# A change to a kernel

A Trainium2 kernel in Tile. Each change is traced through the code before it is run; then its result is given, and at the end why.

## The inputs

From the reference program:

~~~python
D_MODEL = 1024
BATCH = 1
SEQ = 2048
DEPTH = 1
DEC_BATCH = 1
DEC_SEQ = 32
PAST_LEN = 1024
CHUNK = 64
BAND_CHUNKS = 8
WINDOW_A = BAND_CHUNKS * CHUNK
H_A = 8
HD_A = 64
MAX_REL = 128
H_B = 4
DK_B = 64
DV_B = 128
GK_RANK = 16
GK_NORM = 16.0
GLA_BLOCK = 16
D_FF = 2816
CONV_W = 3
EPS = 1e-6
NEG_INF = -1e30
W_A = H_A * HD_A
W_BK = H_B * DK_B
W_BV = H_B * DV_B
IN_SIZES = (W_A, W_A, W_A, W_BK, W_BK, W_BV, W_BV, GK_RANK, D_MODEL, D_MODEL)
D_IN = 3 * W_A + 2 * W_BK + 2 * W_BV + GK_RANK + 2 * D_MODEL
kernel_name = 'hybrid_chunkband_gla_convffn_step'
_drawn_inputs = setup_inputs
def setup_inputs(seed: int = 0) -> dict:
    key = jax.random.key(seed)
    ks = jax.random.split(key, 26)
    kv_rows = min(WINDOW_A, PAST_LEN)
    def nrm(k, shape, scale):
        return jax.random.normal(k, shape, jnp.float32) * scale
    return {
        'x_prompt': nrm(ks[0], (BATCH, SEQ, D_MODEL), 1.0),
        'x_sample': nrm(ks[1], (DEC_BATCH, DEC_SEQ, D_MODEL), 1.0),
        'cache_k_a': nrm(ks[2], (DEPTH, DEC_BATCH, kv_rows, H_A, HD_A), 1.0),
        'cache_v_a': nrm(ks[3], (DEPTH, DEC_BATCH, kv_rows, H_A, HD_A), 1.0),
        'state_gla': nrm(ks[4], (DEPTH, DEC_BATCH, H_B, DK_B, DV_B), 1.0),
        'state_conv': nrm(ks[5], (DEPTH, DEC_BATCH, CONV_W - 1, 2 * D_FF), 1.0),
        'c_prompt': nrm(ks[6], (BATCH, D_MODEL), 1.0),
        'c_sample': nrm(ks[7], (DEC_BATCH, D_MODEL), 1.0),
        'w_ada': nrm(ks[8], (DEPTH, D_MODEL, 6 * D_MODEL), 0.5 * D_MODEL ** -0.5),
        'b_ada': nrm(ks[9], (DEPTH, 6 * D_MODEL), 0.01),
        'g_pre_mix': 1.0 + nrm(ks[10], (DEPTH, D_MODEL), 0.05),
        'g_post_mix': 1.0 + nrm(ks[11], (DEPTH, D_MODEL), 0.05),
        'g_pre_ffn': 1.0 + nrm(ks[12], (DEPTH, D_MODEL), 0.05),
        'g_post_ffn': 1.0 + nrm(ks[13], (DEPTH, D_MODEL), 0.05),
        'w_in': nrm(ks[14], (DEPTH, D_MODEL, D_IN), D_MODEL ** -0.5),
        'w_gk2': nrm(ks[15], (DEPTH, GK_RANK, W_BK), GK_RANK ** -0.5),
        'b_gk': nrm(ks[16], (DEPTH, W_BK), 0.1),
        'rel_bias': nrm(ks[17], (DEPTH, H_A, 2 * MAX_REL + 1), 0.5),
        'g_gla': 1.0 + nrm(ks[18], (DEPTH, DV_B), 0.05),
        'w_br_a': nrm(ks[19], (DEPTH, W_A, D_MODEL), W_A ** -0.5),
        'w_br_b': nrm(ks[20], (DEPTH, W_BV, D_MODEL), W_BV ** -0.5),
        'w_out': nrm(ks[21], (DEPTH, D_MODEL, D_MODEL), D_MODEL ** -0.5),
        'w_up': nrm(ks[22], (DEPTH, D_MODEL, 2 * D_FF), D_MODEL ** -0.5),
        'w_dw': nrm(ks[23], (DEPTH, CONV_W, 2 * D_FF), CONV_W ** -0.5),
        'b_dw': nrm(ks[24], (DEPTH, 2 * D_FF), 0.01),
        'w_down': nrm(ks[25], (DEPTH, D_FF, D_MODEL), D_FF ** -0.5),
    }
def setup_inputs(seed=0):
    import zlib
    import numpy as np
    out = dict(_drawn_inputs(seed))
    spreads = {}
    factors = {'g_post_mix': 4.072, 'g_post_ffn': 3.934, 'rel_bias': 3.326, 'g_gla': 3.955, 'b_dw': 8.0}
    for name, (base, spread) in spreads.items():
        noise = np.random.default_rng([zlib.crc32(name.encode()), seed]).standard_normal(out[name].shape)
        drawn = base * np.exp(spread * noise) if base else spread * noise
        out[name] = __import__('jax').numpy.asarray(drawn.astype(out[name].dtype))
    for name, factor in factors.items():
        out[name] = (out[name] * factor).astype(out[name].dtype)
    return out
~~~

## The kernel

This version passes the check below. Parts that the changes do not touch are left out, as marked.

~~~python
from contextlib import ExitStack
import numpy as np
import concourse.bass as bass
import concourse.tile as tile
from concourse import mybir
from concourse.masks import make_identity
from concourse._compat import with_exitstack
F32 = mybir.dt.float32
F32R = mybir.dt.float32r
U8 = mybir.dt.uint8
AF = mybir.ActivationFunctionType
OP = mybir.AluOpType
AX = mybir.AxisListType
PSUM = bass.MemoryType.PSUM
DRAM = bass.MemoryType.DRAM
D = 1024
KD = 8
TP, TS = 2048, 32
T = TP + TS
NT = 17
HA, HD = 8, 64
FF = 2816
MF = 22
EPS = 1e-6
NEG = -1e30
NCOL = 1552
NB = 416
ND = 260
# ... lines 29 to 31 left out
def dap(ap, offset, dims):
    return bass.AP(tensor=ap.tensor, offset=ap.offset + offset, ap=dims)
def f32(ap):
    return ap.bitcast(F32)
# ... lines 36 to 43 left out
def encoder_step(ctx: ExitStack, tc: tile.TileContext, I, O):
    nc = tc.nc
    def pool(st, name, bufs=1, **kw):
        return st.enter_context(tc.tile_pool(name=name, bufs=bufs, reuse_waits="tile", **kw))
    def split(hi, lo, src, keep=False):
        i = nc.scalar.activation(hi, src, AF.Copy)
        if keep:
            tc.keep_in_program_order(i)
        nc.vector.tensor_sub(lo, src, f32(hi))
    def mm3(out, terms, first=True, last=True):
        n = len(terms)
        for i, (ah, al, bh, bl) in enumerate(terms):
            nc.tensor.matmul(out, ah, bh, start=first and i == 0, stop=False)
            nc.tensor.matmul(out, ah, bl, start=False, stop=False)
            nc.tensor.matmul(out, al, bh, start=False, stop=last and i == n - 1)
    ctx.enter_context(tc.manual_schedule(engines={mybir.EngineType.PE}))
    consts = pool(ctx, "consts")
    dram = ctx.enter_context(tc.tile_pool(name="dram", bufs=1, space=DRAM))
    ident = consts.tile([128, 128], F32, name="ident")
    make_identity(nc, ident)
    eps = consts.tile([128, 1], F32, name="eps")
# ... lines 65 to 67 left out
    ones = consts.tile([128, 128], F32R, name="ones")
    nc.vector.tensor_copy(ones, onef)
    mod = consts.tile([128, 6, KD, 2], F32, name="mod")
# ... lines 71 to 75 left out
    nc.sync.dma_start(bada, I["b_ada"])
    nc.sync.dma_start(gch, I["g_ch"])
    nc.scalar.activation(sc, ct, AF.Sigmoid)
    nc.vector.tensor_mul(sc, sc, ct)
    def ln_exp_table():
        tc.keep_in_program_order(nc.scalar.preload_act_table_set("natural_log_exp_and_others"))
    qs = dram.tile([HA, 128, T], F32, name="qs")
    ks = dram.tile([HA, 128, T], F32, name="ks")
    qbT = dram.tile([256, T], F32, name="qbT")
    kbT = dram.tile([256, T], F32, name="kbT")
    sgT = dram.tile([2048, T], F32, name="sgT")
    vn = dram.tile([T, NCOL], F32, name="vn")
    nbD = dram.tile([HA, 128, 256], F32, name="nbD")
    modD = dram.tile([2, 4 * D], F32, name="modD")
    yaT = dram.tile([512, T], F32, name="yaT")
    ybT = dram.tile([512, T], F32, name="ybT")
    mbT = dram.tile([D, T], F32, name="mbT")
# ... lines 93 to 99 stand in the diff
        nc.vector.tensor_add(m, src, bada[:, v, ks_].unsqueeze(2).to_broadcast([128, n, 2]))
        g = {1: 0, 2: 1, 4: 2, 5: 3}.get(v)
        if g is not None:
            gg = gch[:, g, ks_].unsqueeze(2).to_broadcast([128, n, 2])
            nc.vector.scalar_tensor_tensor(m, m, 1.0 if v in (1, 4) else 0.0, gg, op0=OP.add, op1=OP.mult)
    def rstd_bcast(pl, pps, tag, s, n, w, bufs=1):
        sh = pl.tile([128, w], F32R, name="sh", tag="sh")
        sl = pl.tile([128, w], F32R, name="sl", tag="sl")
        split(sh[:, :n], sl[:, :n], s)
        def finish():
            p = pps.tile([128, 512], F32, name="pst", tag=tag)
            nc.tensor.matmul(p[:, :n], ones, sh[:, :n], start=True, stop=False)
            nc.tensor.matmul(p[:, :n], ones, sl[:, :n], start=False, stop=True)
            r0 = pl.tile([128, w], F32, name="rst0", tag="sh")
            t = pl.tile([128, w], F32, name="rstt", tag="sl")
            r = pl.tile([128, w], F32, name="rstd", tag="rstd", bufs=bufs)
            nc.scalar.activation(r0[:, :n], p[:, :n], AF.Ln, bias=eps, scale=1.0 / D)
            nc.scalar.activation(r0[:, :n], r0[:, :n], AF.Exp, scale=-0.5)
            nc.vector.scalar_tensor_tensor(t[:, :n], p[:, :n], D * EPS, r0[:, :n], op0=OP.add, op1=OP.mult)
            nc.vector.scalar_tensor_tensor(t[:, :n], t[:, :n], -0.5 / D, r0[:, :n], op0=OP.mult, op1=OP.mult)
            nc.vector.scalar_tensor_tensor(r[:, :n], t[:, :n], 1.5, r0[:, :n], op0=OP.add, op1=OP.mult)
            return r[:, :n]
        return finish
# ... lines 123 to 132 left out
    def w_pieces(wp, c0, n, w, kp, wr=2):
        hi = wp.tile([128, KD, w], F32R, name="wh", tag="wh")
        lo = wp.tile([128, KD, w], F32R, name="wl", tag="wl")
        def piece(kk):
            raw = wp.tile([128, kp, w], F32, name="wr", tag="wr", bufs=wr)
# ... lines 138 to 140 left out
        return (hi, lo), [lambda kk=kk: piece(kk) for kk in range(0, KD, kp)]
    def load_w(wp, c0, n, w, kp, wr=2):
# ... lines 143 to 147 left out
        cols = slice(NB * b, NB * b + NB)
# ... lines 149 to 180 left out
    NH = 208
    late_w = {}
    with ExitStack() as st:
# ... lines 184 to 197 left out
        XK = {}
        POOL = {2: (1, 3, 5, 7)}
        def prep_load(hb, q_=nc.sync):
# ... lines 201 to 206 left out
            sq = pp.tile([128, 2, NH], F32, name="sq", tag="sq", bufs=2)
# ... lines 208 to 261 left out
        first = [("Q", 1536), ("K", 1792)]
        w0, steps = zip(*[w_pieces(wp, c0, 256, 272, 2, 2) for _, c0 in first])
        def wave(b, ks_, ps, chunks=range(4)):
# ... lines 265 to 268 left out
            return [psx.tile([128, 512], F32, name="px", tag="px") for _ in range(4)]
# ... lines 270 to 278 left out
        r0 = fin0()
# ... lines 280 to 283 left out
        ps = wave_tiles()
# ... lines 285 to 331 left out
        f3 = fins.pop(3)()
# ... lines 333 to 394 left out
            acc = wa.tile([128, 2, 512], F32, name="acc", tag="acc")
# ... lines 396 to 445 left out
        def side():
            yield from bias_tables()
            for blk in range(4, 12):
                yield from mod_late(blk)
            yield
            yield from mod_turn()
        side_ = side()
        n_chunks = [(512, 2048), (768, 2304), (1024, 2560), (1280, 2816), (0, 1024), (256, 1280)]
        for x, (c0, w0_) in enumerate(n_chunks):
# ... lines 455 to 470 left out
        for x, (kind, c, c0) in enumerate(chunks):
# ... lines 472 to 485 left out
        for _ in range(n):
# ... lines 487 to 512 left out
        at = gp.tile([128, 2, 2, 128], F32, name="att")
# ... lines 514 to 547 left out
            ah = gp.tile([128, 256], F32R, name="ah", tag="ah")
            al = gp.tile([128, 256], F32R, name="al", tag="al")
# ... lines 550 to 611 left out
            po = pO.tile([128, 4, 128], F32, name="po", tag="po")
# ... lines 613 to 662 left out
        def step(gen):
            if gen is not None:
                next(gen, None)
# ... lines 666 to 700 left out
    SEG = 348
    W = SEG + 2
# ... lines 703 to 706 left out
        for x, (src, r0) in enumerate(((sgT, 128 * m), (mbT, 128 * m))):
# ... lines 708 to 718 left out
        return hi, lo, [gates_of(dp, b, m) for m in range(3)]
    with ExitStack() as st:
# ... lines 721 to 726 left out
        psY = pool(att_st, "psY", space=PSUM)
# ... lines 728 to 818 left out
            q2 = at_.tile([128, 256], F32R, name="q2", tag="q2", bufs=3)
# ... lines 820 to 859 left out
            py = psY.tile([128, 256], F32, name="py", tag="py")
# ... lines 861 to 894 left out
            ya = at_.tile([64, 256], F32, name="ya", tag="ya", bufs=2)
# ... lines 896 to 903 left out
        fA, fB = [[x.rearrange("p k t -> p (k t)") for x in h] for h in (hA, hB)]
# ... lines 905 to 998 left out
        for x, (h, g) in enumerate(units):
# ... lines 1000 to 1008 left out
            events.sort(key=lambda e: e[0])
            for _, gen in events:
                if gen is not None:
                    next(gen, None)
            for _ in cur:
                pass
        att_st.close()
        pX = pool(ctx, "mhl", side="right")
        mhl = pX.tile([128, 12 * W], F32R, name="mhl", tag="mhl")
        mh, ml = area(mhl, 0, KD, ND), area(mhl, KD * ND, KD, ND)
        fp0 = pool(ctx, "ff0", side="right")
        s1 = ctx.enter_context(ExitStack())
        dp = pool(s1, "dD1", side="right")
# ... lines 1022 to 1030 stand in the diff
    def last_weights():
        raws = []
        for k in range(4, KD):
            if k % 2 == 0:
                raw = d3.tile([128, KD, ND], F32, name="wq", tag="oD", bufs=2).rearrange("p k n -> p (k n)")
            raws.append(raw[:, D * (k % 2):D * (k % 2) + D])
            nc.sync.dma_start(raws[-1], I["w_out"][128 * k:128 * k + 128, :])
        for k in range(4, KD):
            for c in range(0, D, 256):
                split(wo_[0][k][:, c:c + 256], wo_[1][k][:, c:c + 256], raws[k - 4][:, c:c + 256])
                yield
    def merge(b, loads, step, each=lambda m: None):
        hi, lo, sgs = loads
        for m in range(KD):
            ms = slice(128 * m, 128 * m + 128)
            each(m)
# ... lines 1047 to 1055 stand in the diff
            nc.scalar.activation(mh[:, m], sg[:, 0], AF.Copy, scale=0.5)
# ... lines 1057 to 1063 stand in the diff
        def mms(p, m, ks_):
            ms = slice(128 * m, 128 * m + 128)
            mm3(p[:, :ND], [(wo_[0][k][:, ms], wo_[1][k][:, ms], mh[:, k], ml[:, k]) for k in ks_],
                first=ks_[0] == 0, last=ks_[-1] == KD - 1)
        head = [psY.tile([128, 512], F32, name="po", tag="po") for _ in range(3)]
        for k in range(KD - 1):
            next(rest, None)
            for m, p in enumerate(head):
                mms(p, m, [k])
        for m in range(KD):
            if m < 3:
                p = head[m]
                mms(p, m, [KD - 1])
            else:
                p = psY.tile([128, 512], F32, name="po", tag="po")
                mms(p, m, range(KD))
            nc.scalar.copy(o[:, m], p[:, :ND])
            if m == 0:
                nc.scalar.activation(sa, p[:, :ND], AF.Square)
            else:
                sq = d3.tile([128, ND], F32, name="sqD", tag="sqD", bufs=2)
                nc.scalar.activation(sq, p[:, :ND], AF.Square)
                nc.vector.tensor_add(sa, sa, sq)
# ... lines 1087 to 1094 stand in the diff
            return xt
        xs = [load(m) for m in range(2)]
        yield
        yield
        r = fin()
        sa = d3.tile([128, ND], F32, name="sa2", tag="sa2")
        for m in range(KD):
            if m + 2 < KD:
                xs.append(load(m + 2))
            for a, e, s in parts(t0, ND):
                nc.vector.scalar_tensor_tensor(o[:, m, a:e], o[:, m, a:e], mod[:, 2, m, s:s + 1], r[:, a:e],
                                               op0=OP.mult, op1=OP.mult)
            nc.gpsimd.tensor_add(o[:, m], o[:, m], xs[m])
            if m == 0:
                nc.scalar.activation(sa, o[:, m], AF.Square)
            else:
                sq = d3.tile([128, ND], F32, name="sqD", tag="sqD", bufs=2)
                nc.scalar.activation(sq, o[:, m], AF.Square)
                nc.vector.tensor_add(sa, sa, sq)
# ... lines 1114 to 1120 stand in the diff
        yield
        r = fin()
        for m in range(KD):
            h2 = d3.tile([128, ND], F32, name="h2", tag="h2", bufs=2)
            mul = nc.gpsimd if m % 2 else nc.vector
            mul.tensor_mul(h2, o[:, m], r)
            for a, e, s in parts(t0, ND):
                nc.scalar.activation(h2[:, a:e], h2[:, a:e], AF.Identity, bias=mod[:, 3, m, s:s + 1],
                                     scale=mod[:, 4, m, s:s + 1])
            nc.sync.dma_start(h2T[128 * m:128 * m + 128, t0:t0 + ND], h2)
            if m == KD - 1:
                ndone[0] += 1
            if m % 2:
                yield
    NBLK = T // ND
    queue = []
    ndone = [0]
    lens = (SEG, SEG, SEG - 2, SEG - 2, SEG - 2, SEG - 2)
    segs = [(sum(lens[:i]), n) for i, n in enumerate(lens)]
    WP = (W, W - 2, W)
    def load_h(raw, pieces, w):
        for x, k, i in pieces:
            t0 = segs[i][0]
            rows = h2T[128 * k:128 * k + 128, :]
            r = raw[:, x]
            if i == 0:
                nc.gpsimd.memset(r[:, 0:2], 0.0)
                nc.sync.dma_start(r[:, 2:w], rows[:, 0:w - 2])
            elif i < 5:
                nc.sync.dma_start(r[:, 0:w], rows[:, t0 - 2:t0 - 2 + w])
            else:
                o = TP - t0 + 2
# ... lines 1153 to 1176 stand in the diff
    def step():
        while queue and next(queue[0], 1) == 1:
            queue.pop(0)
        sum_step()
    rest = last_weights()
    def each(m):
        if m >= 2:
            for _ in range(2):
                next(rest, None)
    for b in range(NBLK - 1):
        merge(b, loads, step, each)
        loads = block_loads(dp, b + 1)
# ... lines 1189 to 1231 stand in the diff
    LIVE = {}
    def ring(key):
        for a, c in RING:
            if not any(x is a and abs(y - c) < 1024 for x, y in LIVE.values()):
                LIVE[key] = a, c
# ... lines 1237 to 1391 stand in the diff
            hq.pop(0)
    early = [5]
    def first():
        step()
        hstep()
# ... lines 1397 to 1544 stand in the diff
def _shape_constants():
    s = np.arange(128)[:, None]
    t = np.arange(128)[None, :]
    inter = s <= t
    end = s > t
    def level(w):
        mid = t // (2 * w) * (2 * w) + w
        return np.where(t >= mid, (s >= mid) & (s <= t), (s > t) & (s < mid))
# ... lines 1553 to 1557 left out
_OUTS = {"yT": (1024, 2080), "k_aT": (512, 544), "v_a": (544, 512), "gla_prompt": (256, 128),
         "gla_sample": (256, 128), "conv": (128, 44, 4)}
def kernel(**inputs):
# ... lines 1561 to 1579 left out
    arrays, I, O = {}, {}, {}
    for k, v in h.items():
        v = np.ascontiguousarray(v)
        arrays[f"in_{k}_dram"] = v
        I[k] = nc.dram_tensor(f"in_{k}_dram", v.shape, mybir.dt.from_np(v.dtype), kind="ExternalInput").ap()
    for k, shape in _OUTS.items():
        O[k] = nc.dram_tensor(f"out_{k}_dram", shape, F32, kind="ExternalOutput").ap()
# ... lines 1587 to 1593 left out
    conv = np.ascontiguousarray(r["conv"].transpose(2, 1, 0)).reshape(4, 5632)
# ... lines 1595 to 1597 left out
~~~

## The check

Each version is built for the chip and then run in the instruction-level simulator with its race detector on. The run must end, and the outputs must be finite and agree with the reference within bounds. A version can fail by a data race, a semaphore race, a deadlock, NaN or inf, wrong values, a read of memory that it has not written, or a refusal by the build. The simulator fills memory that was never written with NaN and refuses most reads of bytes that still belong to an earlier tile. Tile gives a tile its slot at its first write; tiles of one tag take their slots in the order in which the code first writes them, while other ready work may be reordered; a deadlock over slots is found when the kernel is built. The race detector takes semaphore waits and drains, with what follows from them, as order. Queue order serves between TensorE's matmuls and transposes, except in the row-tile case below; on another engine it does not order a compute instruction's write after an earlier compute instruction's read, whatever the distance. It also counts as data races, when nothing orders them, two engines on one PSUM bank and 32-partition quadrant, reads included; two matmuls from different row tiles of one tiling mode into one bank and quadrant; and two Pool instructions in which different Q7 cores both read or both write the same 16 partitions, the cores being counted from each operand's start partition. A wait on an engine's compute instruction covers its earlier compute instructions. Most reads of SBUF or PSUM bytes last written under another tensor's name are refused, padding included.

## Change 1, to the kernel above

~~~diff
--- before.py
+++ after.py
@@ -93,7 +93,10 @@
     x1T = dram.tile([D, T], F32, name="x1T")
     h2T = dram.tile([D, T], F32, name="h2T")
     hT = dram.tile([3, 4, 512, 350], F32, name="hT")
+    sW = dram.tile([MF, 4, 128, 512], F32, name="sW")
+    sD = dram.tile([48, 128, 512], F32, name="sD")
     actD = dram.tile([3, MF, 128, 2, 348], F32, name="actD")
+    aT = dram.tile([3, 4, 11 * 128, 348], F32, name="aT")
     def mod_finish(v, k0, n, src):
         ks_ = slice(k0, k0 + n)
         m = mod[:, v, ks_, :]
@@ -1022,9 +1025,10 @@
         loads = block_loads(dp, 0, ya_)
         pull(filler, 1 << 20)
     mix.close()
-    psX = pool(ctx, "psX", bufs=2, space=PSUM)
-    psY = pool(ctx, "psY", bufs=3, space=PSUM)
-    psR = pool(ctx, "psR", space=PSUM)
+    psst = ctx.enter_context(ExitStack())
+    psX = pool(psst, "psX", bufs=2, space=PSUM)
+    psY = pool(psst, "psY", bufs=3, space=PSUM)
+    psR = pool(psst, "psR", space=PSUM)
     s3 = ctx.enter_context(ExitStack())
     d3 = pool(s3, "dD3")
     ln_exp_table()
@@ -1047,9 +1051,7 @@
             if m + 3 < KD:
                 sgs.append(gates_of(dp, b, m + 3))
             sg = sgs[m]
-            if m % 2 == 0:
-                ad = psX.tile([128, 2, 512], F32, name="ad", tag="ad")
-            p = ad[:, m % 2]
+            p = psX.tile([128, 512], F32, name="px", tag=f"x{m % 2}")
             mm3(p[:, :ND], [(wa_[0][k][:, ms], wa_[1][k][:, ms], hi[:, k], lo[:, k]) for k in range(4)])
             nc.vector.scalar_tensor_tensor(sg[:, 0], sg[:, 0], 1.0, p[:, :ND], op0=OP.add, op1=OP.mult)
             nc.gpsimd.tensor_add(sg[:, 0], sg[:, 0], sg[:, 1])
@@ -1057,7 +1059,7 @@
             nc.vector.scalar_tensor_tensor(ml[:, m], sg[:, 0], 0.5, f32(mh[:, m]), op0=OP.mult, op1=OP.subtract)
             if m < KD - 2 and m % 2 == 0:
                 step()
-    def project(b, step):
+    def project(b, step, ps=psR):
         t0 = ND * b
         o = d3.tile([128, KD, ND], F32, name="oD", tag="oD", bufs=2)
         sa = d3.tile([128, ND], F32, name="sa", tag="sa")
@@ -1087,8 +1089,8 @@
             step()
             if m >= 2:
                 step()
-        return norms(t0, o, rstd_bcast(d3, psR, "pr", sa, ND, ND))
-    def norms(t0, o, fin):
+        return norms(t0, o, rstd_bcast(d3, ps, "pr", sa, ND, ND), ps)
+    def norms(t0, o, fin, ps):
         def load(m):
             xt = d3.tile([128, ND], F32, name="xD", tag="xD", bufs=3)
             nc.sync.dma_start(xt, I["xT"][128 * m:128 * m + 128, t0:t0 + ND])
@@ -1114,7 +1116,7 @@
             nc.sync.dma_start(x1T[128 * m:128 * m + 128, t0:t0 + ND], o[:, m])
             if m < KD - 1:
                 yield
-        fin = rstd_bcast(d3, psR, "pr", sa, ND, ND)
+        fin = rstd_bcast(d3, ps, "pr", sa, ND, ND)
         yield
         yield
         yield
@@ -1153,24 +1155,27 @@
                 nc.sync.dma_start(r[:, 0:o], rows[:, t0 - 2:TP])
                 nc.gpsimd.memset(r[:, o:o + 2], 0.0)
                 nc.sync.dma_start(r[:, o + 2:o + 2 + TS], rows[:, TP:T])
+    hts = [fp0] * 3
     def h_tile():
-        return fp0.tile([128, 2, W], F32, name="ht", tag="ht", bufs=3)
+        hts.append(hts.pop(0))
+        return hts[-1].tile([128, 2, W], F32, name="ht", tag="ht", bufs=3 if hts[-1] is fp0 else 1)
     def sums(p):
         w = WP[p]
         for j in range(4):
             x, y = h_tile(), h_tile()
             load_h(x, [(0, j, 2 * p), (1, j, 2 * p + 1)], w)
             load_h(y, [(0, 4 + j, 2 * p), (1, 4 + j, 2 * p + 1)], w)
-            yield
+            for _ in range(3):
+                yield
             x0, x1, y0, y1 = x[:, 0, :w], x[:, 1, :w], y[:, 0, :w], y[:, 1, :w]
-            nc.gpsimd.tensor_sub(x0, x1, x0)
-            nc.gpsimd.tensor_sub(x1, y1, x1)
-            nc.gpsimd.tensor_sub(y1, y1, x0)
-            nc.gpsimd.tensor_sub(y0, y0, y1)
+            nc.vector.tensor_sub(x0, x1, x0)
+            nc.vector.tensor_sub(x1, y1, x1)
+            nc.vector.tensor_sub(y1, y1, x0)
+            nc.vector.tensor_sub(y0, y0, y1)
             for i, v in ((0, x), (2, y)):
                 nc.sync.dma_start(dap(hT, ((4 * p + i) * 512 + 128 * j) * W, [[W, 128], [512 * W, 2], [1, w]]), v[:, :, :w])
             yield
-    sumq = [(3, sums(0)), (6, sums(1)), (8, sums(2))]
+    sumq = [(3, sums(0)), (NBLK + 1, sums(1)), (NBLK + 1, sums(2))]
     def sum_step():
         while sumq and ndone[0] >= sumq[0][0] and next(sumq[0][1], 1) == 1:
             sumq.pop(0)
@@ -1189,43 +1194,58 @@
         queue.append(project(b, step))
     merge(NBLK - 1, loads, step)
     s1.close()
-    ffst = ctx.enter_context(ExitStack())
-    fp = pool(ffst, "ff", side="right")
+    UNITS = [(p, None) for p in range(3)] + [(p, g) for p in range(3) for g in range(3)]
+    NM = [MF] * 3 + [4] * 9
+    NK = [4] * 3 + [4, 4, 3] * 3
+    WIDTH = list(WP) + [WP[p] - 2 for p in range(3) for _ in range(3)]
     cw = fp0.tile([128, 44, 4], F32, name="cw")
     stT = fp0.tile([128, 44, 2], F32, name="stT")
     uc = fp0.tile([128, 44, 4], F32, name="uc")
     nc.sync.dma_start(cw, I["conv_w"])
     nc.sync.dma_start(stT, I["conv_st"])
-    OPS = ("B11", "T2", "T1", "B21", "T3", "B22", "T4")
+    fp = pool(ctx, "ff", side="right")
+    hts.append(fp)
+    NRAW = 8
+    raws_ = fp.tile([128, NRAW * 512], F32, name="raws")
+    OPS = ("B11", "T2", "T1", "T3", "B21", "B22", "T4")
     HP = [[area(a, c + 4 * W * x, 4, W) for x in range(2)]
-          for a, c in [(fA[1], 8 * W * i) for i in range(4)] + [(fA[0], 8 * W * i) for i in range(4)]
-          + [(fB[0], 0), (fB[1], 0)]]
-    HB = {"B11": (0, 0), "B21": (4, 0), "B22": (4, 1)}
+          for a, c in [(fA[1], 8 * W * i) for i in range(4)] + [(fA[0], 8 * W * i) for i in range(4)] + [(fB[0], 0)]]
+    HB = {"B11": (0, 0), "B21": (1, 0), "B22": (1, 1)}
     HT = {"T1": 0, "T3": 1, "T4": 2, "T2": 3}
-    HO = {}
+    HO, HLIVE = {}, {}
     def load_ops(todo):
         raws = {}
         def load(i):
-            p, x, j = todo[i]
-            w = WP[p]
-            raws[i] = raw = h_tile()
-            if x in HB:
+            u, x, j, n = todo[i]
+            p, g = UNITS[u]
+            w = WIDTH[u]
+            raws[i] = r = h_tile()
+            if g is None and x in HB:
                 k, s = HB[x]
-                load_h(raw, [(y, k + j + y, 2 * p + s) for y in range(2)], w)
+                load_h(r, [(y, 4 * k + j + y, 2 * p + s) for y in range(2)], w)
+            elif g is None:
+                nc.sync.dma_start(r[:, :, :w], dap(hT, ((4 * p + HT[x]) * 512 + 128 * j) * W,
+                                                   [[W, 128], [128 * W, 2], [1, w]]))
+            elif x in HB:
+                k, s = HB[x]
+                nc.sync.dma_start(r[:, :n, :w], dap(actD, ((p * MF + 8 * g + 2 * j + k) * 256 + s) * SEG,
+                                                    [[2 * SEG, 128], [512 * SEG, n], [1, w]]))
             else:
-                nc.sync.dma_start(raw[:, :, :w], dap(hT, ((4 * p + HT[x]) * 512 + 128 * j) * W,
-                                                     [[W, 128], [128 * W, 2], [1, w]]))
-        todo = [(p, x, j) for p, x in todo for j in (0, 2)]
+                nc.sync.dma_start(r[:, :n, :w], dap(aT, ((4 * p + HT[x]) * 11 + 4 * g + j) * 128 * SEG,
+                                                    [[SEG, 128], [128 * SEG, n], [1, w]]))
+        todo = [(u, x, j, min(2, NK[u] - j)) for u, x in todo for j in (0, 2)]
         load(0)
         if len(todo) > 1:
             load(1)
         yield
-        for i, (p, x, j) in enumerate(todo):
+        for i, (u, x, j, n) in enumerate(todo):
             if i + 2 < len(todo):
                 load(i + 2)
-            hi, lo = HO[p, x] = HP[(7 * p + OPS.index(x)) % 10]
-            w = WP[p]
-            split(hi[:, j:j + 2, :w], lo[:, j:j + 2, :w], raws.pop(i)[:, :, :w])
+            at = (7 * u + OPS.index(x)) % len(HP)
+            assert HLIVE.setdefault(at, (u, x)) == (u, x)
+            hi, lo = HO[u, x] = HP[at]
+            w = WIDTH[u]
+            split(hi[:, j:j + n, :w], lo[:, j:j + n, :w], raws.pop(i)[:, :n, :w])
             yield
     RING = [(fA[0], 9216 + 1024 * i) for i in range(4)] + [(fB[1], 2048)] + [(fB[1], 1024 * i) for i in range(2)] \
         + [(fB[0], 1024 * i) for i in range(3)] + [(fA[1], 11200 + 1024 * i) for i in range(2)]
@@ -1237,155 +1257,251 @@
                 RING.remove((a, c))
                 RING.append((a, c))
                 return [area(a, c + 512 * x, 4, 128) for x in range(2)]
-    f2 = None
-    ups = iter([(p, m) for p in range(3) for m in range(MF)])
-    RU, WO, srcs = [], {}, [fp]
-    def load_up():
-        for p, m in ups:
-            raws = []
-            src = srcs[-1]
-            srcs.insert(0, srcs.pop())
-            for x in range(2):
-                raw = src.tile([128, KD, 128], F32, name="wur", tag=f"wur{x}")
-                nc.sync.dma_start(raw, dap(I["w_up"], x * FF + 128 * m, [[2 * FF, 128], [128 * 2 * FF, KD], [1, 128]]))
-                raws.append(raw)
-            RU.append((p, m, raws))
-            break
+    WO = {}
+    free = list(range(NRAW))
+    WOPS = ("A11", "S2", "S1", "S3", "A12", "S4", "A22")
+    SUM = {"S1": 0, "S2": 1, "S3": 2, "S4": 3}
+    QUARTER = {"A11": (0, 0), "A12": (0, 1), "A21": (1, 0), "A22": (1, 1)}
+    def raw(i, n=4):
+        return raws_[:, 512 * i:512 * i + 128 * n].rearrange("p (k n) -> p k n", n=128)
+    def w_rows(u, m, x):
+        g = UNITS[u][1]
+        if x in QUARTER:
+            c, k = QUARTER[x]
+            if g is None:
+                return dap(I["w_up"], (1024 * k + c) * FF + 128 * m, [[2 * FF, 128], [128 * 2 * FF, 4], [1, 128]])
+            return dap(I["w_down"], (1024 * g + 128 * k) * D + 128 * (m + 4 * c), [[D, 128], [256 * D, NK[u]], [1, 128]])
+        dst, i = (sW, 4 * m + SUM[x]) if g is None else (sD, 16 * g + 4 * m + SUM[x])
+        return dap(dst, i * 512 * 128, [[512, 128], [128, NK[u]], [1, 128]])
     def weights():
-        while RU:
-            p, m, (a, g) = RU.pop(0)
-            a11, a12, a21, a22 = a[:, 0:4], a[:, 4:8], g[:, 0:4], g[:, 4:8]
-            s = [fp.tile([128, 4, 128], F32, name=f"s{i}", tag=f"s{i}") for i in range(4)]
-            for x, y in (("A11", a11), ("S2", s[1]), ("S1", s[0]), ("A12", a12), ("S3", s[2]), ("S4", s[3]), ("A22", a22)):
-                if x == "A11":
-                    nc.gpsimd.tensor_add(s[0], a21, a22)
-                    nc.gpsimd.tensor_sub(s[1], s[0], a11)
-                elif x == "S1":
-                    nc.gpsimd.tensor_sub(s[2], a11, a21)
-                    nc.gpsimd.tensor_sub(s[3], a12, s[1])
-                hi, lo = WO[p, m, x] = ring((p, m, x))
-                nc.scalar.activation(hi, y, AF.Copy)
-                sub = nc.gpsimd if x == "A22" else nc.vector
-                sub.tensor_sub(lo, y, f32(hi))
-                if x == "A22":
-                    load_up()
+        todo = []
+        for u, (p, g) in enumerate(UNITS):
+            for m in range(NM[u]):
+                todo += [(u, m, x) for x in (("A21", "A22", "A11", "A12") if p == 0 else WOPS)]
+        at = {}
+        def fetch():
+            while todo and free and len(at) < NRAW - 2:
+                u, m, x = todo.pop(0)
+                at[u, m, x] = i = free.pop(0)
+                nc.sync.dma_start(raw(i, NK[u]), w_rows(u, m, x))
+        def release(i):
+            free.append(i)
+            fetch()
+        def part(u, m, x, i):
+            while True:
+                place = ring((u, m, x))
+                if place:
+                    break
                 yield
-    U3 = fp.tile([128, W], F32, name="u3")
-    def prod(out, p, m, x, y, first):
-        wh, wl = WO[p, m, x]
-        hi, lo = HO[p, y]
-        w = WP[p]
-        for k in range(4):
+            n = NK[u]
+            hi, lo = WO[u, m, x] = place
+            split(hi[:, :n], lo[:, :n], raw(i, n))
+        def total(u, m, x, eng, op, out, a, b):
+            n = NK[u]
+            getattr(eng, op)(raw(out, n), raw(a, n), raw(b, n))
+            nc.sync.dma_start(w_rows(u, m, x), raw(out, n))
+        fetch()
+        for u, (p, g) in enumerate(UNITS):
+            for m in range(NM[u]):
+                if p == 0:
+                    a11, a12, a21, a22 = [at.pop((u, m, x)) for x in ("A11", "A12", "A21", "A22")]
+                    s1, s2 = free.pop(0), free.pop(0)
+                    total(u, m, "S1", nc.gpsimd, "tensor_add", s1, a21, a22)
+                    total(u, m, "S2", nc.gpsimd, "tensor_sub", s2, s1, a11)
+                    total(u, m, "S3", nc.gpsimd, "tensor_sub", a21, a11, a21)
+                    fetch()
+                    for x, i in zip(WOPS, (a11, s2, s1, a21, a12, a12, a22)):
+                        if x == "S4":
+                            total(u, m, "S4", nc.vector, "tensor_sub", a12, a12, s2)
+                            release(s2)
+                        yield from part(u, m, x, i)
+                        if x not in ("S2", "A12"):
+                            release(i)
+                        yield
+                else:
+                    for x in WOPS:
+                        i = at.pop((u, m, x))
+                        yield from part(u, m, x, i)
+                        release(i)
+                        yield
+    wq = weights()
+    def prod(out, u, m, x, y, first):
+        while (u, m, x) not in WO:
+            next(wq)
+        wh, wl = WO[u, m, x]
+        hi, lo = HO[u, y]
+        w, n = WIDTH[u], NK[u]
+        for k in range(n):
             for i, (l_, r_) in enumerate(((wh, hi), (wh, lo), (wl, hi))):
                 nc.tensor.matmul(out[:, :w], l_[:, k], r_[:, k, :w], start=first and k == 0 and i == 0,
-                                 stop=k == 3 and i == 2, skip_group_check=True)
-        del LIVE[p, m, x]
-    def conv_outputs(u, c):
+                                 stop=k == n - 1 and i == 2, skip_group_check=True)
+        del LIVE[u, m, x]
+        if m == NM[u] - 1:
+            del HLIVE[(7 * u + OPS.index(y)) % len(HP)]
+    def conv_outputs(x, c):
         o = TP - segs[5][0] + 2
-        nc.vector.tensor_copy(u[:, o:o + 2], stT[:, c, :])
-        nc.vector.tensor_copy(uc[:, c, 0:2], u[:, o - 2:o])
-        nc.vector.tensor_copy(uc[:, c, 2:4], u[:, o + TS:o + TS + 2])
-    def conv(y, u, c, o):
-        nc.scalar.activation(y[:, :, :o], u[:, :, 2:2 + o], AF.Identity, bias=cw[:, c, 3:4], scale=cw[:, c, 2:3])
+        nc.scalar.copy(uc[:, c, 0:2], x[:, o - 2:o])
+        nc.scalar.copy(uc[:, c, 2:4], x[:, o + TS:o + TS + 2])
+        nc.vector.tensor_copy(x[:, o:o + 2], stT[:, c, :])
+    def conv(y, x, c, o):
+        nc.scalar.activation(y[:, :, :o], x[:, :, 2:2 + o], AF.Identity, bias=cw[:, c, 3:4], scale=cw[:, c, 2:3])
         for j in (1, 0):
-            nc.vector.scalar_tensor_tensor(y[:, :, :o], u[:, :, j:j + o], cw[:, c, j:j + 1], y[:, :, :o],
+            nc.vector.scalar_tensor_tensor(y[:, :, :o], x[:, :, j:j + o], cw[:, c, j:j + 1], y[:, :, :o],
                                            op0=OP.mult, op1=OP.add)
-    def g_half(p, m, b, p1, ya):
-        w = WP[p]
-        o = w - 2
-        prod(b, p, m, "A22", "T4", False)
-        nc.vector.tensor_add(CG[:, 0, :w], b[:, :w], p1[:, 0, :w])
-        conv(YG, CG, m + MF, o)
+    made = []
+    def act_sums():
+        while made:
+            p, j, x, y = made.pop(0)
+            o = WP[p] - 2
+            x0, x1, y0, y1 = x[:, 0, :o], x[:, 1, :o], y[:, 0, :o], y[:, 1, :o]
+            nc.vector.tensor_sub(x0, x1, x0)
+            nc.vector.tensor_sub(x1, y1, x1)
+            nc.vector.tensor_sub(y1, y1, x0)
+            nc.vector.tensor_sub(y0, y0, y1)
+            for i, v in ((0, x), (2, y)):
+                nc.sync.dma_start(dap(aT, ((4 * p + i) * 11 + j) * 128 * SEG, [[SEG, 128], [11 * 128 * SEG, 2], [1, o]]),
+                                  v[:, :, :o])
+    def up_g(p, m, g, ya, before):
+        o = WP[p] - 2
+        conv(YG, g, m + MF, o)
         nc.vector.tensor_mul(ya[:, :, :o], ya[:, :, :o], YG[:, :, :o])
         nc.sync.dma_start(actD[p, m, :, :, :o], ya[:, :, :o])
-    def up(p, m, prev, side):
-        w = WP[p]
-        o = w - 2
-        ad = psX.tile([128, 2, 512], F32, name="ad", tag="ad")
-        p1, ya = P1[m % 2], YA[m % 2]
-        prod(ad[:, 0], p, m, "A11", "B11", True)
-        nc.scalar.copy(p1[:, 0, :w], ad[:, 0, :w])
+        if m % 2:
+            made.append((p, m // 2, before, ya))
+    ORDER = (0, 4, 1, 5, 2, 6, 3, 7)
+    ACC = {}
+    def down_sum(p, grp, c, x, first):
+        o = WP[p] - 2
+        if grp == 0:
+            ACC[p, c] = spare.pop(0)
+            nc.scalar.copy(ACC[p, c][:, :, :o], x[:, :, :o])
+            return
+        a = ACC[p, c][:, :, :o]
+        nc.vector.tensor_add(a, a, x[:, :, :o])
+        if grp == 2:
+            q = sa if first else sq
+            nc.scalar.activation(q[:, :, :o], a, AF.Square)
+            if not first:
+                nc.vector.tensor_add(sa[:, :, :o], sa[:, :, :o], sq[:, :, :o])
+            flat = ACC[p, c].rearrange("p s w -> p (s w)")
+            e = SEG + TP - segs[5][0]
+            for s, v in ((0, flat[:, :e]), (1, flat[:, e:])) if p == 2 else ((0, a), ):
+                nc.scalar.activation(v, v, AF.Copy, scale=mod[:, 5, c, s:s + 1])
+    def block(u, m, prev, side):
+        p, grp = UNITS[u]
+        w = WIDTH[u]
+        ad = psA.tile([128, 2, 512], F32, name="ad", tag="ad")
+        g = psG.tile([128, 2, 512], F32, name="g", tag="g")
+        prod(ad[:, 0], u, m, "A11", "B11", True)
+        if u == 0 and m < 2:
+            nc.tensor.matmul(g[:, 0], WO[u, m, "A11"][0][:, 0], WO[u, m, "A11"][0].rearrange("p k n -> p (k n)"),
+                             start=True, stop=True, skip_group_check=True)
+        nc.scalar.copy(g[:, 0, :w], ad[:, 0, :w])
         side()
         if prev:
-            g_half(*prev)
+            prev()
         side()
-        b = psY.tile([128, 512], F32, name="po", tag="po")
-        prod(b, p, m, "S2", "T2", True)
-        nc.vector.tensor_add(U2[:, 0, :w], b[:, :w], p1[:, 0, :w])
+        prod(g[:, 0], u, m, "S2", "T2", False)
+        nc.scalar.copy(U2[:, :w], g[:, 0, :w])
         side()
-        prod(ad[:, 1], p, m, "S1", "T1", True)
-        nc.scalar.copy(P5[:, 0, :w], ad[:, 1, :w])
+        prod(ad[:, 1], u, m, "S1", "T1", True)
+        nc.scalar.copy(P5[:, :w], ad[:, 1, :w])
         side()
-        prod(ad[:, 0], p, m, "A12", "B21", False)
+        prod(g[:, 0], u, m, "S3", "T3", False)
+        nc.vector.tensor_add(g[:, 1, :w], g[:, 0, :w], P5[:, :w])
+        if u == 2:
+            conv_outputs(g[:, 1], m + MF)
         side()
-        prod(b, p, m, "S3", "T3", False)
-        nc.vector.tensor_add(U3[:, :w], b[:, :w], p1[:, 0, :w])
-        nc.gpsimd.tensor_add(CG[:, 1, :w], U3[:, :w], P5[:, 0, :w])
-        if p == 2:
-            conv_outputs(CG[:, 1], m + MF)
+        prod(ad[:, 0], u, m, "A12", "B21", False)
+        act_sums()
         side()
-        prod(ad[:, 1], p, m, "S4", "B22", False)
-        nc.vector.tensor_add(ad[:, 1, :w], ad[:, 1, :w], U2[:, 0, :w])
-        if p == 2:
+        prod(ad[:, 1], u, m, "S4", "B22", False)
+        nc.vector.tensor_add(ad[:, 1, :w], ad[:, 1, :w], U2[:, :w])
+        if u == 2:
             conv_outputs(ad[:, 1], m)
-        conv(ya, ad, m, o)
-        nc.scalar.activation(ya[:, :, :o], ya[:, :, :o], AF.Gelu_apprx_tanh)
+        if grp is None:
+            YA.append(YA.pop(0))
+            before, ya = YA[-2:]
+            o = w - 2
+            conv(ya, ad, m, o)
+            nc.scalar.activation(ya[:, :, :o], ya[:, :, :o], AF.Gelu_apprx_tanh)
+        else:
+            down_sum(p, grp, m, ad, m == 0)
         side()
-        return p, m, b, p1, ya
-    AP_ = [(fA[1], i) for i in range(3, 8)] + [(fA[0], i) for i in range(9)] + [(fB[0], 0), (fB[0], 1)] \
-        + [(fB[1], 0), (fB[1], 1)] + [(fA[1], i) for i in (0, 1, 2, 8)]
-    AO, WD = {}, {}
-    def load_acts(p):
+        def rest():
+            prod(g[:, 0], u, m, "A22", "T4", False)
+            if grp is None:
+                up_g(p, m, g, ya, before)
+            else:
+                down_sum(p, grp, m + 4, g, False)
+        return rest
+    def cols_of(p):
+        t0, t1 = segs[2 * p][0], segs[5][0]
+        if p < 2:
+            return [(0, t0, WP[p] - 2, 2, 0)]
+        return [(0, t0, SEG - 2, 1, 0), (SEG, t1, TP - t1, 1, 0), (SEG + TP - t1 + 2, TP, TS, 1, 1)]
+    def move(p, x, dst, m, load):
+        for i, (a, t, n, k, s) in enumerate(cols_of(p)):
+            d = dap(dst, 128 * m * T + t, [[T, 128], [n, k], [1, n]])
+            y = x[:, :, :n] if k == 2 else x[:, a // SEG:a // SEG + 1, a % SEG:a % SEG + n]
+            q_ = nc.scalar if p == 2 and (i + m) % 2 and not load else nc.sync
+            q_.dma_start(*((y, d) if load else (d, y)))
+    def post(p):
         o = WP[p] - 2
-        raws = {}
-        def load(k):
-            if k < MF:
-                raws[k] = h_tile()
-                nc.sync.dma_start(raws[k][:, :, :o], actD[p, k, :, :, :o])
-        load(0)
-        load(1)
+        final = p == 2
+        for _ in range(0 if final else 3):
+            yield
+        ln_exp_table()
+        at = (7 * (3 * p + 6) + 8) % len(HP)
+        assert at not in HLIVE
+        HLIVE[at] = p
+        sh, sl = [x[:, 0:2, :o] for x in HP[at]]
+        split(sh, sl, sa[:, :, :o])
+        xs = {}
+        def x1_load(m):
+            xs[m] = x = h_tile()[:, :, :SEG]
+            if final:
+                e = TP - segs[5][0]
+                nc.gpsimd.memset(x[:, 0, SEG - 2:], 0.0)
+                nc.gpsimd.memset(x[:, 1, e:e + 2], 0.0)
+            move(p, x, x1T, m, True)
+        for m in ORDER[:4 if final else 0]:
+            x1_load(m)
+        for _ in range(0 if final else 5):
+            yield
+        q2 = psA.tile([128, 2, 512], F32, name="ad", tag="ad")
+        for s in range(2):
+            nc.tensor.matmul(q2[:, s, :o], ones, sh[:, s], start=True, stop=False)
+            nc.tensor.matmul(q2[:, s, :o], ones, sl[:, s], start=False, stop=True)
+        del HLIVE[at]
+        r = q2 if final else sa
+        for s in range(2):
+            q, r0 = q2[:, s, :o], sq[:, s, :o]
+            nc.scalar.activation(r0, q, AF.Ln, bias=eps, scale=1.0 / D)
+            nc.scalar.activation(r0, r0, AF.Exp, scale=-0.5)
+            nc.vector.scalar_tensor_tensor(q, q, D * EPS, r0, op0=OP.add, op1=OP.mult)
+            nc.vector.scalar_tensor_tensor(q, q, -0.5 / D, r0, op0=OP.mult, op1=OP.mult)
+            nc.vector.scalar_tensor_tensor(r[:, s, :o], q, 1.5, r0, op0=OP.add, op1=OP.mult)
         yield
-        for k in range(MF):
-            load(k + 2)
-            a, i = AP_[k]
-            hi, lo = AO[p, k] = [a[:, 4 * SEG * i + 2 * SEG * x:4 * SEG * i + 2 * SEG * (x + 1)]
-                                 .rearrange("p (s w) -> p s w", s=2) for x in range(2)]
-            split(hi[:, :, :o], lo[:, :, :o], raws.pop(k)[:, :, :o])
+        for i, m in enumerate(ORDER):
+            acc = ACC.pop((p, m))
+            a = acc[:, :, :o]
+            if not final:
+                x1_load(m)
+                yield
+                yield
+            nc.vector.tensor_mul(a, a, r[:, :, :o])
+            add = nc.vector if final and i % 2 else nc.gpsimd
+            add.tensor_add(a, a, xs.pop(m)[:, :, :o])
+            move(p, acc, O["yT"], m, False)
+            spare.append(acc)
+            if final and i < 4:
+                x1_load(ORDER[i + 4])
             yield
-    def down_weights():
-        RING[:] = [(fr, 1024 * i) for i in range(5)]
-        todo = [(p, m, q) for p in range(3) for m in range(KD) for q in range(3)]
-        raws = []
-        def load():
-            if todo:
-                p, m, q = todo.pop(0)
-                n = min(8, MF - 8 * q)
-                raw = f2.tile([128, KD, 128], F32, name="wdr", tag=f"wur{nraw[0] % 2}")
-                nraw[0] += 1
-                nc.sync.dma_start(raw[:, :n], dap(I["w_down"], 1024 * q * D + 128 * m, [[D, 128], [128 * D, n], [1, 128]]))
-                raws.append((p, m, q, n, raw))
-        nraw = [0]
-        load()
-        load()
-        while raws:
-            p, m, q, n, raw = raws.pop(0)
-            for j in range(0, n, 4):
-                e = min(4, n - j)
-                key = p, m, 2 * q + j // 4
-                place = ring(key)
-                while not place:
-                    yield
-                    place = ring(key)
-                hi, lo = WD[key] = place
-                split(hi[:, :e], lo[:, :e], raw[:, j:j + e])
-                if j + 4 >= n:
-                    load()
-                yield
-    def all_weights():
-        yield from weights()
-        yield from down_weights()
-    wq = all_weights()
-    load_up()
+    pending = []
+    def pend():
+        while pending and next(pending[0], 1) == 1:
+            pending.pop(0)
     hq = [load_ops([(0, x) for x in OPS[:4]])]
     def hstep():
         while hq and next(hq[0], 1) == 1:
@@ -1397,148 +1513,51 @@
         if early[0]:
             early[0] -= 1
             next(wq)
-    queue.append(project(NBLK - 1, first))
+    class Spare:
+        def tile(self, shape, dt, name, tag):
+            return psG.tile([128, 2, 512], F32, name="g", tag="g")[:, 1]
+    queue.append(project(NBLK - 1, first, Spare()))
+    psst.close()
+    psA = pool(ctx, "psA2", bufs=2, space=PSUM)
+    psG = pool(ctx, "psG", bufs=2, space=PSUM)
     for _ in range(2):
         next(wq)
     hq.append(load_ops([(0, x) for x in OPS[4:]]))
     while hq:
         hstep()
     work = pX.tile([128, 12 * W], F32, name="work", tag="mhl")
-    def mhl_area(i, n):
-        return work[:, W * i:W * i + W * n].rearrange("p (x w) -> p x w", w=W)
-    def mhl_flat(c):
-        return work[:, c:c + 2 * SEG].rearrange("p (x w) -> p x w", w=SEG)
-    YA = [mhl_area(0, 2), mhl_area(2, 2)]
-    CG, YG = mhl_area(4, 2), mhl_area(6, 2)
-    P1 = [mhl_area(8, 1), mhl_area(9, 1)]
-    P5, U2 = mhl_area(10, 1), mhl_area(11, 1)
-    prev = None
-    for p in range(3):
-        for m in range(MF):
-            def side():
-                step()
-                next(wq, None)
-                hstep()
-            if p < 2:
-                if m in (14, 16, 18):
-                    hq.append(load_ops([(p + 1, OPS[(m - 14) // 2])]))
-                elif m == MF - 1:
-                    hq.append(load_ops([(p + 1, x) for x in OPS[3:]]))
-            prev = up(p, m, prev, side)
-            if p == 0 and f2 is None and not queue:
+    YA = [work[:, 2 * W * i:2 * W * i + 2 * W].rearrange("p (x w) -> p x w", w=W) for i in range(4)]
+    YG = work[:, 8 * W:10 * W].rearrange("p (x w) -> p x w", w=W)
+    P5, U2 = work[:, 10 * W:11 * W], work[:, 11 * W:12 * W]
+    def side():
+        step()
+        next(wq, None)
+        hstep()
+        pend()
+    f2 = prev = None
+    for u, (p, grp) in enumerate(UNITS):
+        for m in range(NM[u]):
+            if u == 0 and m >= 2 and ndone[0] == NBLK:
+                ndone[0] += 1
+            if u + 1 < len(UNITS):
+                ahead_ = {14: [0], 17: [1], 21: range(2, 7)} if grp is None else {1: [0], 2: [1], 3: range(2, 7)}
+                if m in ahead_:
+                    hq.append(load_ops([(u + 1, OPS[i]) for i in ahead_[m]]))
+            prev = block(u, m, prev, side)
+            if u == 0 and f2 is None and not queue:
                 s3.close()
                 f2 = pool(ctx, "ff2")
-                fr = f2.tile([128, 5 * 1024], F32R, name="ring")
-                RING[:] = [(fr, 1024 * i) for i in range(5)] + [(fA[0], 11200 + 1024 * i) for i in range(2)] \
-                    + [(fA[1], 11200 + 1024 * i) for i in range(2)]
-                srcs.append(f2)
-                load_up()
-            if p == 2 and m == MF - 2:
-                hq.append(load_acts(0))
-    g_half(*prev)
-    ffst.close()
-    f3 = pool(ctx, "f3", side="right")
-    S2 = 2 * SEG
-    acc_ = f3.tile([128, 4, 2, SEG], F32, name="acc")
-    ACC = [acc_[:, m] for m in range(4)] + [mhl_flat(S2 * m) for m in range(4)]
-    sa, sq, rs = [f3.tile([128, 2, SEG], F32, name=x) for x in ("saF", "sqF", "rsF")]
-    sh, sl = [a[:, 9 * 2 * S2:9 * 2 * S2 + S2].rearrange("p (s w) -> p s w", s=2) for a in fA]
-    ln_exp_table()
-    def cols_of(p):
-        t0 = segs[2 * p][0]
-        if p < 2:
-            return [(0, t0, WP[p] - 2, 2, 0)]
-        t1 = segs[5][0]
-        return [(0, t0, SEG - 2, 1, 0), (SEG, t1, TP - t1, 1, 0), (SEG + TP - t1 + 2, TP, TS, 1, 1)]
-    def post(p):
-        o = WP[p] - 2
-        cols = cols_of(p)
-        def move(x, dst, m, load):
-            for a, t, n, k, s in cols:
-                d = dap(dst, 128 * m * T + t, [[T, 128], [n, k], [1, n]])
-                if k == 2:
-                    y = x[:, :, :n]
-                else:
-                    y = x[:, a // SEG:a // SEG + 1, a % SEG:a % SEG + n]
-                nc.sync.dma_start(*((y, d) if load else (d, y)))
-        places = [mhl_flat(S2 * (4 + i)) for i in range(2)]
-        if p == 2:
-            for _ in range(3):
-                x = h_tile()[:, :, :SEG]
-                nc.gpsimd.memset(x[:, :, SEG - 2:], 0.0)
-                nc.gpsimd.memset(x[:, 1, cols[2][0] - SEG - 2:cols[2][0] - SEG], 0.0)
-                places.append(x)
-        xs = {}
-        def x1_load(m):
-            if m < KD:
-                xs[m] = places[m % len(places)]
-                move(xs[m], x1T, m, True)
-        for m in range(len(places)):
-            x1_load(m)
-        split(sh[:, :, :o], sl[:, :, :o], sa[:, :, :o])
-        for _ in range(3):
-            yield
-        for s in range(2):
-            q = psY.tile([128, 512], F32, name="po", tag="po")
-            nc.tensor.matmul(q[:, :o], ones, sh[:, s, :o], start=True, stop=False)
-            nc.tensor.matmul(q[:, :o], ones, sl[:, s, :o], start=False, stop=True)
-            r0, t = sq[:, s, :o], rs[:, s, :o]
-            nc.scalar.activation(r0, q[:, :o], AF.Ln, bias=eps, scale=1.0 / D)
-            nc.scalar.activation(r0, r0, AF.Exp, scale=-0.5)
-            nc.vector.scalar_tensor_tensor(t, q[:, :o], D * EPS, r0, op0=OP.add, op1=OP.mult)
-            nc.vector.scalar_tensor_tensor(t, t, -0.5 / D, r0, op0=OP.mult, op1=OP.mult)
-            nc.vector.scalar_tensor_tensor(t, t, 1.5, r0, op0=OP.add, op1=OP.mult)
-            yield
-        for m in range(KD):
-            a = ACC[m]
-            if p < 2:
-                nc.vector.scalar_tensor_tensor(a[:, :, :o], a[:, :, :o], mod[:, 5, m, 0:1], rs[:, :, :o],
-                                               op0=OP.mult, op1=OP.mult)
-            else:
-                af, rf = [x.rearrange("p s w -> p (s w)") for x in (a, rs)]
-                e = cols[2][0]
-                for c0, c1, s in ((0, e, 0), (e, S2, 1)):
-                    nc.vector.scalar_tensor_tensor(af[:, c0:c1], af[:, c0:c1], mod[:, 5, m, s:s + 1], rf[:, c0:c1],
-                                                   op0=OP.mult, op1=OP.mult)
-            add = nc.vector if p == 2 and m % 2 else nc.gpsimd
-            add.tensor_add(a[:, :, :o], a[:, :, :o], xs[m][:, :, :o])
-            move(a, O["yT"], m, False)
-            x1_load(m + len(places))
-            yield
-    pending = []
-    def pend():
-        while pending and next(pending[0], 1) == 1:
-            pending.pop(0)
-    for p in range(3):
-        o = WP[p] - 2
-        for m in range(KD):
-            if m == KD - 1 and p < 2:
-                hq.append(load_acts(p + 1))
-            ad = psX.tile([128, 2, 512], F32, name="ad", tag="ad")
-            for k in range(MF):
-                while (p, k) not in AO:
-                    hstep()
-                while (p, m, k // 4) not in WD:
-                    next(wq)
-                wh, wl = WD[p, m, k // 4]
-                ah, al = AO[p, k]
-                for s in range(2):
-                    mm3(ad[:, s, :o], [(wh[:, k % 4], wl[:, k % 4], ah[:, s, :o], al[:, s, :o])],
-                        first=k == 0, last=k == MF - 1)
-                if k % 4 == 3 or k == MF - 1:
-                    del LIVE[p, m, k // 4]
-                    next(wq, None)
-                if m == KD - 1:
-                    hstep()
-                if k % 2:
-                    pend()
-            x = sq if m else sa
-            nc.scalar.activation(x[:, :, :o], ad[:, :, :o], AF.Square)
-            nc.scalar.copy(ACC[m][:, :, :o], ad[:, :, :o])
-            if m:
-                nc.vector.tensor_add(sa[:, :, :o], sa[:, :, :o], sq[:, :, :o])
-        pending.append(post(p))
-        pend()
+                fr = f2.tile([128, 2 * 1024], F32R, name="ring")
+                sa, sq = [f2.tile([128, 2, SEG], F32, name=x) for x in ("saF", "sqF")]
+                acc2 = f2.tile([128, 12 * SEG], F32, name="acc2")
+                spare = [x[:, 2 * SEG * c:2 * SEG * c + 2 * SEG].rearrange("p (s w) -> p s w", w=SEG)
+                         for x, n in ((work, 5), (acc2, 6)) for c in range(n)]
+                RING[:] = [(fr, 1024 * i) for i in range(2)] + [(fA[0], 11200 + 1024 * i) for i in range(2)] \
+                    + [(fA[1], 11200 + 1024 * i) for i in range(2)] + [(fB[1], 1024 * i) for i in range(3)]
+        if grp == 2 and p < 2:
+            pending.append(post(p))
+    prev()
+    pending.append(post(2))
     while pending:
         pend()
     nc.sync.dma_start(O["conv"], uc)
~~~

### Trace

1. Hunks in order.
- DRAM tiles `sW` [22,4,128,512], `sD` [48,128,512], `aT` [3,4,1408,348] are added.
- `psX`, `psY`, `psR` move to `psst`; `merge` takes tags `x0`, `x1`.
- `project` and `norms` take a pool `ps`.
- `h_tile` rotates over `hts`; `sums` moves to VectorE; `sumq` thresholds 3, 9, 9.
- `raws_` (8 slots of 512), `HP` cut to 9, `load_ops` gains `actD` and `aT` sources.
- `weights` stores sums to `sW`/`sD`; `block` uses `ad` (psA) and `g` (psG), with ScalarE seeding `g[:, 0]`.
- `down_sum`, `act_sums`, new `post`; `Spare`, `psA`, `psG`; `ACC` slots from `work` and `acc2`.

2. PSUM banks. Before `psst.close()`: `x0`, `x1` at 2 bufs = 4 banks, `po` 3, `pr` 1, total 8. After: `ad` 2 banks × 2, `g` 2 banks × 2, total 8. Is `psG` bound when `Spare.tile` runs? `project` only builds `finish`; `fin()` runs inside `norms` for block 7, stepped from `side()` after `psG = pool(...)`. Earlier `norms` still use `psR`: `project(7)` calls `first` 8 + 6 = 14 times and `merge(7)` steps 3 times. One `norms` needs about 2 + 7 + 4 + 4 yields plus the exit, and its second `fin()` comes near step 13, so block 6 is past `psR` before the close if each block drains in 17 steps.

3. The seeded accumulation. `nc.scalar.copy(g[:, 0, :w], ad[:, 0, :w])` is followed by `prod(g[:, 0], u, m, "S2", "T2", False)`, with no start flag. The Trainium skill, "PSUM — Partial Sum Buffer", states that ScalarE writes leave the written-bits alone, and that a matmul without the first flag overwrites where the bit is clear. So plane 0 of both `g` slots needs set bits. The dummy matmul `if u == 0 and m < 2` writes all 512 columns of `g[:, 0]` with `start=True`. Do m=0 and m=1 land on different slots?

4. Order of first writes on tag `g`, bufs 2. Block (0,0) writes its `g` at once: tile 1. Its first `side()` steps `norms(7)` to the first yield, the second `side()` to the second yield, the third runs `fin()`: `Spare` tile 2, written on plane 1 only. With tile 1 held until `rest()` in block (0,1), tile 2 takes the other slot and is released after the Ln and multiplies. Block (0,1) writes tile 3 while tile 1 still lives, so it takes the slot of tile 2 and gets the dummy matmul. Both plane-0 banks are primed, and no later `start=True` targets plane 0 of `g`; `Spare` returns `[:, 1]`, a different bank.

5. The second `Spare` tile. Seven `side()` calls run per block. Step 3 handles m=0 of the norm loop, steps 4 to 9 m=1 to 6, step 10 m=7 and the first of four yields, steps 11 to 13 the others, step 14 calls `fin()`. Step 14 is the seventh `side()` of block (0,1), after `prev()` issued A22·T4 and `up_g` of tile 1 (between steps 8 and 9). Tile 4 then takes tile 1's slot while tile 3 lives. Block (0,2) writes tile 5 before `prev()` releases tile 3, so it needs tile 4's slot; tile 4's readers were issued earlier and depend on nothing later. No slot cycle arises here.

6. Algebra, with h = [B11 B12; B21 B22]. `sums`: x0 = B12−B11 (T1), x1 = B22−B12 (T3), y1 = B22−T1 (T2), y0 = B21−T2. Stores put x at i=0,1 and y at 2,3, matching `HT`. `g0` = P1 + S2·T2 = U2, copied; plus S3·T3 = U3; `g1` = U3 + P5 = C22; `ad0` = P1 + A12·B21 = C11; `ad1` = P5 + S4·B22 + U2 = C12; `g0` + A22·(B21−T2) = C21. Each VectorE add has one PSUM input. `ad0` continues with `start=False` after a start on `ad1`, another bank.

7. Raw slots. `fetch` stops at `len(at) < 6`, leaving 2 free. At (0,0) four entries pop, `s1`, `s2` take the last two; `free` is empty. Releases: a11 (at=3, fetched), s1, a21, s2, a12, a22; `at` reaches 6 after four releases and the last two stay free. `free.pop(0)` twice succeeds at m=1. `a21` is overwritten after S1 read it, `a12` after its A12 split, both tracked on `raws_`. `sW` index `4*m+SUM` is written at u=0 and read at u=1,2; `sD` index up to 16·2+12+3 = 47, written at u=3..5 with the same `NK` as its readers.

8. `HLIVE` with 9 places: unit u holds 7u..7u+6. Unit u+1 ops 0 and 1 take the two free places; op 2 takes unit u's B11 place, deleted at the first `prod` of the last block, and its split comes at the second `side()`. Each op needs two `hstep`s, so ops 2 to 6 split at sides 2-3, 4-5, 6-7 and sides 1-2, 3-4 of the next block. Op 5 (B22... index 5) reuses T3's place, long freed; op 6 reuses B21's. B21 is op 4, done before use; B22 is used after side 6; T4 a block later. `post(0)`: at = 50 % 9 = 5; unit 6 holds 6,7,8,0..3, and unit 7 op 1 takes 5 only at m=2. The deletion comes at pend 9, in block m=1, which is earlier.

9. `aT` for the last pair. `up_g(p, 21)` appends to `made` in `prev()`; the next block's `act_sums` consumes it. For p=2 that is block (3,0), read at u=11. `YA` has 4 areas: the pair (m−1, m) is consumed in block m+1 after its fifth product, and block m+1 writes a third area.

10. `spare` overlaps. `work` slots cover 0..3480 elements, over `YA` and `YG` (0..3500). First pop is `down_sum` in block (3,0): `work[0:696]` = `YA` area 0, after `act_sums` in the same block. `up_g(2,21)` ran in `prev()` earlier. All are the same tile, so Tile orders them. Count: p=0 takes 8 of 11, leaving 3. Unit 6 pops at blocks m=0 (1), m=1 (`prev` 2, own 3), m=2 `prev` needs a fourth. `post(0)` pends from block (6,0), side 1: three yields, five yields, then pend 9 does the norm, pends 10, 11 the load yields, pend 12 the first `spare.append`, then every 3 pends: 15, 18, 21, 24. Pop 4 follows side 15 (two returned), pop 5 side 20, pop 6 side 22, pop 7 side 27, pop 8 side 29. Supply stays ahead.

11. Is `sa` complete when `post(0)` splits it? The last `down_sum(0,2,7,g)` runs in `prev()` after side 1; the split is at pend 4. Closed.

12. Uninitialised reads. For p=2, o=348, but segment 4 holds 346 tokens; the up width is 350 and `load_h` fills it. Segment 5 starts at 1734, o index 316, fills to 350. `ACC` has all 348 columns written, so `flat` is written; for p=1 only `a` is used. `x1_load` final zeroes columns 346.. of row 0 and 314..316 of row 1; loads cover 0..346, 0..314, 316..348. Four final loads need four `ht` slots: 3 from `fp0`, 1 from `fp`, in rotation.

13. `conv_outputs` reads PSUM on ScalarE then writes on VectorE in one tile; Tile serialises same-bank pairs. `hT` for p=1 waits for `ndone` = 9, set at m≥2, and finishes 16 steps later, before m=14. The SBUF total cannot be formed; the sizes of `fA`, `fB` are left out.

14. Forecast. The riskiest access is the seeded `prod(g[:, 0], ..., False)`, closed by the dummy matmul under `if u == 0 and m < 2` and the slot order of steps 4 and 5. Remaining risks are SBUF space, not decidable from the printed lines, and ring overlap with `HP`. A pass is expected.

Verdict before the run: it passes the check (chance of passing: 62 in 100).

### Result

The version passed the check. It also gave the right result on a Trainium2 chip.

## Why change 1 passed

A near version read memory that it had not written, or went out of bounds:

~~~text
RuntimeError: Attempt to read data for sbuf tensor acc2_22899 (id: 2812) accessed memory that's potentially conflicting with
  - xD_22544 (line 1095, id: 2790)
~~~

From that version to this one:

~~~diff
--- before.py
+++ after.py
@@ -1386,6 +1386,6 @@
             flat = ACC[p, c].rearrange("p s w -> p (s w)")
             e = SEG + TP - segs[5][0]
-            for c0, c1, s in ((0, e, 0), (e, 2 * SEG, 1)) if p == 2 else ((0, SEG + o, 0), ):
-                nc.scalar.activation(flat[:, c0:c1], flat[:, c0:c1], AF.Copy, scale=mod[:, 5, c, s:s + 1])
+            for s, v in ((0, flat[:, :e]), (1, flat[:, e:])) if p == 2 else ((0, a), ):
+                nc.scalar.activation(v, v, AF.Copy, scale=mod[:, 5, c, s:s + 1])
     def block(u, m, prev, side):
         p, grp = UNITS[u]
~~~

The tightest place is the modulation scale in `down_sum`. For p=1, `WP[1]` is 348, so `o` is 346, while each `ACC` row is `SEG` = 348 wide. `nc.scalar.copy(ACC[p, c][:, :, :o], x[:, :, :o])` leaves columns 346 and 347 of both rows unwritten.

The near version scaled `flat[:, 0:SEG + o]`, 694 contiguous elements, which cross columns 346 and 347 of row 0. For p=0 and p=2, `o` is 348 and no gap exists. p=0 takes the five `work` slots and `acc2` slots 0 to 2, written in full. The first three pops of p=1 take `acc2` slots 3 to 5, never written under that name. `ff2` opens after `s3.close()`, so those bytes last belonged to a `dD3` tile. This fits the message, which names `acc2_22899` and `xD_22544`; it does not name the instruction, and the only changed reader is that `nc.scalar.activation`.

The rule comes from the check and the message: most reads of bytes last written under another tensor's name are refused, padding included. The passing line `if p == 2 else ((0, a), )` scales only `a = ACC[p, c][:, :, :o]`, and `flat` is used only where `o` equals `SEG`. The near version on a chip: not run; apart from that activation, no shown reader uses those two columns.

The trace in hindsight. Step 12 decided it: `flat` is read only for p=2, "for p=1 only `a` is used". Step 2's "near step 13" is one short: the second `fin()` comes at step 2 + 1 + 6 + 1 + 3 + 1 = 14. Step 8's "reuses T3's place, long freed; op 6 reuses B21's" holds as well: op 5 of unit u+1 sits at 7u+12 ≡ 7u+3 (T3) and op 6 at 7u+13 ≡ 7u+4 (B21), modulo 9. Steps 13 and 14 left SBUF space and ring overlap with `HP` open, SBUF space since the sizes of `fA` and `fB` are not printed. The result settles SBUF space and ring overlap with `HP`; the chip run supports the seeded `g[:, 0]` accumulation of steps 3 to 5.

To carry over. When a tile with rows padded to `SEG` is written only up to `:o` and later read through a flattened view, check every case where `o` is below `SEG`, and which slots are in first use after another pool closed.
